# A change to a kernel

A Trainium2 kernel in Tile. Each change is traced through the code before it is run; then its result is given, and at the end why.

## The inputs

From the reference program:

~~~python
D_MODEL = 1024
BATCH = 1
SEQ = 1024
DEPTH = 1
DEC_BATCH = 1
DEC_SEQ = 512
PAST_LEN = 128
HEAD_DIM = 64
N_META = 16
GRID_W = 64
Q_BLOCK = 128
ROPE_THETA = 10000.0
NORM_EPS = 1e-6
MIX_WIDTH = D_MODEL
A_WIDTH = MIX_WIDTH // 2
A_Q_HEADS = A_WIDTH // HEAD_DIM
A_KV_HEADS = A_Q_HEADS // 4
A_GROUP = A_Q_HEADS // A_KV_HEADS
B_WIDTH = MIX_WIDTH - A_WIDTH
B_V_DIM = 2 * HEAD_DIM
B_HEADS = B_WIDTH // B_V_DIM
A_Q_COLS = A_Q_HEADS * HEAD_DIM
A_KV_COLS = A_KV_HEADS * HEAD_DIM
B_QK_COLS = B_HEADS * 2 * HEAD_DIM
B_V_COLS = B_HEADS * B_V_DIM
IN_COLS = A_Q_COLS + 2 * A_KV_COLS + 2 * B_QK_COLS + B_V_COLS
D_FF = ((8 * D_MODEL // 3 + 255) // 256) * 256
CONV_WIDTH = 3
kernel_name = "hymba_gqa_axial_diffattn_convglu_encoder"
_drawn_inputs = setup_inputs
def setup_inputs(seed: int = 0) -> dict:
    key = jax.random.key(seed)
    ks = jax.random.split(key, 20)
    f32 = jnp.float32
    def nrm(k, shape, scale):
        return jax.random.normal(k, shape, f32) * scale
    def gain(k, shape):
        return 1.0 + 0.02 * jax.random.normal(k, shape, f32)
    return {
        "x_prompt": nrm(ks[0], (BATCH, SEQ, D_MODEL), 1.0),
        "x_sample": nrm(ks[1], (DEC_BATCH, DEC_SEQ, D_MODEL), 1.0),
        "meta_tokens": nrm(ks[2], (N_META, D_MODEL), 1.0),
        "g_mix": gain(ks[3], (DEPTH, D_MODEL)),
        "w_in": nrm(ks[4], (DEPTH, D_MODEL, IN_COLS), D_MODEL ** -0.5),
        "g_qnorm_a": gain(ks[5], (DEPTH, HEAD_DIM)),
        "g_knorm_a": gain(ks[6], (DEPTH, HEAD_DIM)),
        "lambda_q1": nrm(ks[7], (DEPTH, HEAD_DIM), 0.1),
        "lambda_k1": nrm(ks[8], (DEPTH, HEAD_DIM), 0.1),
        "lambda_q2": nrm(ks[9], (DEPTH, HEAD_DIM), 0.1),
        "lambda_k2": nrm(ks[10], (DEPTH, HEAD_DIM), 0.1),
        "g_subln": gain(ks[11], (DEPTH, B_V_DIM)),
        "w_out": nrm(ks[12], (DEPTH, MIX_WIDTH, D_MODEL), MIX_WIDTH ** -0.5),
        "g_ffn": gain(ks[13], (DEPTH, D_MODEL)),
        "w_ff_gate": nrm(ks[14], (DEPTH, D_MODEL, D_FF), D_MODEL ** -0.5),
        "w_ff_up": nrm(ks[15], (DEPTH, D_MODEL, D_FF), D_MODEL ** -0.5),
        "conv_w": nrm(ks[16], (DEPTH, CONV_WIDTH, D_FF), CONV_WIDTH ** -0.5),
        "conv_b": nrm(ks[17], (DEPTH, D_FF), 0.01),
        "w_ff_down": nrm(ks[18], (DEPTH, D_FF, D_MODEL), D_FF ** -0.5),
        "g_final": gain(ks[19], (D_MODEL,)),
    }
def setup_inputs(seed=0):
    import zlib
    import numpy as np
    out = dict(_drawn_inputs(seed))
    spreads = {}
    factors = {'g_mix': 3.036,
     'g_qnorm_a': 8.0,
     'g_knorm_a': 8.0,
     'lambda_k1': 178.624,
     'lambda_q2': 7.147,
     'lambda_k2': 8.0,
     'g_subln': 4.719,
     'g_ffn': 3.844,
     'conv_b': 22.421,
     'g_final': 22.745,
     'lambda_q1': 64.0}
    for name, (base, spread) in spreads.items():
        noise = np.random.default_rng([zlib.crc32(name.encode()), seed]).standard_normal(out[name].shape)
        drawn = base * np.exp(spread * noise) if base else spread * noise
        out[name] = __import__('jax').numpy.asarray(drawn.astype(out[name].dtype))
    for name, factor in factors.items():
        out[name] = (out[name] * factor).astype(out[name].dtype)
    return out
~~~

## The kernel

This version passes the check below.

~~~python
from contextlib import ExitStack
import numpy as np
import concourse.bass as bass
import concourse.bacc as bacc
import concourse.tile as tile
from concourse import mybir
from concourse.bass_utils import run_bass_kernel_spmd
from concourse.masks import make_identity
from concourse._compat import with_exitstack
F32 = mybir.dt.float32
F32R = mybir.dt.float32r
AF = mybir.ActivationFunctionType
ALU = mybir.AluOpType
AX = mybir.AxisListType
PSUM = bass.MemoryType.PSUM
DRAM = bass.MemoryType.DRAM
P = 128
D = 1024
KT = D // P
NMETA = 16
HD = 64
DFF = 2816
NFF = DFF // P
EPS = 1e-6
LAM_INIT = 0.2
SEQS = (1024, 512)
GRID_W = 64
THETA = 10000.0
QA, KA, VA, QB, KB, VB = 0, 4, 5, 6, 10, 14
SLOT = {0: 0, 1: 1, 2: 2, 3: 3, 4: 4, 6: 5, 7: 6, 8: 7, 9: 8, 10: 9, 11: 10, 12: 11, 13: 12}
HALVES = np.arange(P).reshape(2, 2, 32).transpose(1, 0, 2).reshape(P)
V_GMIX, V_GFFN, V_GFIN = 0, 8, 16
V_GQ, V_GK, V_GSUB = 24, 25, 26
V_CW = 27
V_CB = V_CW + 3 * NFF
V_LAM = V_CB + NFF
V_N = V_LAM + 4 * HD
def even_chunks(total, cap):
    cnt = -(-total // cap)
    w = -(-total // cnt)
    w += w % 2
    out, c = [], 0
    while c < total:
        out.append((c, min(w, total - c)))
        c += w
    return out
class Ctx:
    pass
class Psum:
    def __init__(self, tc, name, **bufs):
        self.es = ExitStack()
        self.pools = {tag: self.es.enter_context(tc.tile_pool(name=f"{name}_{tag}", bufs=b, space=PSUM,
                                                              reuse_waits="tile"))
                      for tag, b in bufs.items()}
    def tile(self, rows, cols, tag):
        return self.pools[tag].tile([P, 512], F32, name=f"ps_{tag}", tag=tag)[:rows, :cols]
def pool(ctx, g, name, bufs, side):
    return ctx.enter_context(g.tc.tile_pool(name=name, bufs=bufs, side=side, reuse_waits="tile"))
def rsqrt_newton(g, tp, out, src, w):
    nc = g.nc
    v = tp.tile([P, w], F32, name="rs_v", tag="rs_v", bufs=1)
    y = tp.tile([P, w], F32, name="rs_y", tag="rs_y", bufs=1)
    t = tp.tile([P, w], F32, name="rs_t", tag="rs_t", bufs=1)
    nc.vector.tensor_scalar(out=v, in0=src, scalar1=EPS, scalar2=None, op0=ALU.add)
    nc.scalar.activation(y, v, AF.Ln)
    nc.scalar.activation(y, y, AF.Exp, scale=-0.5)
    nc.gpsimd.tensor_tensor(out=t, in0=y, in1=y, op=ALU.mult)
    nc.vector.scalar_tensor_tensor(out=t, in0=t, scalar=-0.5, in1=v, op0=ALU.mult, op1=ALU.mult)
    nc.vector.scalar_tensor_tensor(out=out, in0=t, scalar=1.5, in1=y, op0=ALU.add, op1=ALU.mult)
def split(g, hi, lo, src, lo_engine=None):
    nc = g.nc
    nc.scalar.copy(hi, src)
    (lo_engine or nc.vector).tensor_tensor(out=lo, in0=src, in1=hi.bitcast(F32), op=ALU.subtract)
def mm3(g, ps, whi, wlo, xhi, xlo, start, stop):
    nc = g.nc
    nc.tensor.matmul(ps, lhsT=whi, rhs=xhi, start=start, stop=False)
    nc.tensor.matmul(ps, lhsT=whi, rhs=xlo, start=False, stop=False)
    nc.tensor.matmul(ps, lhsT=wlo, rhs=xhi, start=False, stop=stop)
def dense(g, ps, w, xhi, xlo, c0, cw):
    whi, wlo = w
    for k in range(KT):
        mm3(g, ps, whi[:, k * P:(k + 1) * P], wlo[:, k * P:(k + 1) * P],
            xhi[:, k, c0:c0 + cw], xlo[:, k, c0:c0 + cw], k == 0, k == KT - 1)
def load_weight(g, wp, src, fbufs=2, bufs=2):
    nc = g.nc
    w = wp.tile([P, D], F32, name="w_f", tag="w_f", bufs=fbufs)
    nc.sync.dma_start(out=w, in_=src)
    hi = wp.tile([P, D], F32R, name="w_hi", tag="w_hi", bufs=bufs)
    lo = wp.tile([P, D], F32R, name="w_lo", tag="w_lo", bufs=bufs)
    split(g, hi, lo, w)
    return hi, lo
def projection(ctx, g, s, side):
    nc, tc = g.nc, g.tc
    n = SEQS[s] + NMETA
    chunks = [(c, min(3 * P, n - c)) for c in range(0, n, 3 * P)] if s == 0 else [(0, 2 * P), (2 * P, n - 2 * P)]
    cm = max(w for _, w in chunks)
    xp = pool(ctx, g, f"px{s}", 1, side)
    wp = pool(ctx, g, f"pw{s}", 2, side)
    xhi = xp.tile([P, KT, n], F32R, name="xhi")
    xlo = xp.tile([P, KT, n], F32R, name="xlo")
    rstd = xp.tile([P, n], F32, name="rstd")
    def load_tables(which):
        out = []
        for i in range(2):
            tb = xp.tile([P, n], F32, name="rope", tag="rope", bufs=2)
            nc.sync.dma_start(out=tb, in_=g.rope_in[2 * which + i][:, :n])
            out.append(tb)
        return out
    with tc.tile_pool(name=f"ps{s}", bufs=2, side=side, reuse_waits="tile") as sp:
        acc = sp.tile([P, n], F32, name="acc", bufs=1)
        for k in range(KT):
            x = sp.tile([P, n], F32, name="x", tag="x")
            nc.sync.dma_start(out=x, in_=g.xT[s][k * P:(k + 1) * P, :])
            gk = g.vec[:, V_GMIX + k:V_GMIX + k + 1]
            nc.scalar.activation(xhi[:, k, :], x, AF.Copy, scale=gk)
            nc.vector.scalar_tensor_tensor(out=xlo[:, k, :], in0=x, scalar=gk,
                                           in1=xhi[:, k, :].bitcast(F32), op0=ALU.mult, op1=ALU.subtract)
            if k == 0:
                nc.scalar.activation(acc, x, AF.Square)
            else:
                sq = sp.tile([P, n], F32, name="sq", tag="sq", bufs=1)
                nc.scalar.activation(sq, x, AF.Square)
                nc.gpsimd.tensor_tensor(out=acc, in0=acc, in1=sq, op=ALU.add)
        for c0, cw in chunks:
            ps = g.psum.tile(P, cw, "mm")
            nc.tensor.matmul(ps, lhsT=g.ones_d, rhs=acc[:, c0:c0 + cw], start=True, stop=True)
            rsqrt_newton(g, sp, rstd[:, c0:c0 + cw], ps, cw)
    tp = pool(ctx, g, f"pt{s}", 2, side)
    def tmp(name, w, tag=None, bufs=2, dt=F32):
        return tp.tile([P, cm], dt, name=name, tag=tag or name, bufs=bufs)[:, :w]
    def rotary(j, c0, cw, src, cos, sin):
        u = tmp("u", cw)
        w = tmp("w", cw)
        cc = slice(c0, c0 + cw)
        nc.vector.tensor_tensor(out=u, in0=src, in1=cos[:, cc], op=ALU.mult)
        nc.vector.tensor_tensor(out=w[0:HD], in0=src[HD:P], in1=sin[HD:P, cc], op=ALU.mult)
        nc.vector.tensor_tensor(out=w[HD:P], in0=src[0:HD], in1=sin[0:HD, cc], op=ALU.mult)
        nc.gpsimd.tensor_tensor(out=u, in0=u, in1=w, op=ALU.add)
        hi = tmp("hi", cw, dt=F32R)
        lo = tmp("lo", cw, dt=F32R)
        split(g, hi, lo, u, nc.gpsimd)
        nc.sync.dma_start(out=g.qk[s][SLOT[j], 0, :, cc], in_=hi.bitcast(F32))
        nc.sync.dma_start(out=g.qk[s][SLOT[j], 1, :, cc], in_=lo.bitcast(F32))
    tab = load_tables(0)
    for j in (KA, QA, QA + 1, QA + 2, QA + 3):
        w = load_weight(g, wp, g.w_in[j])
        gn = g.vec[:, V_GK:V_GK + 1] if j == KA else g.vec[:, V_GQ:V_GQ + 1]
        for c0, cw in chunks:
            ps = g.psum.tile(P, cw, "mm")
            dense(g, ps, w, xhi, xlo, c0, cw)
            t = tmp("t", cw)
            nc.vector.tensor_tensor(out=t, in0=ps, in1=rstd[:, c0:c0 + cw], op=ALU.mult)
            sq = tmp("sq", cw, tag="w")
            nc.scalar.activation(sq, t, AF.Square)
            ps = g.psum.tile(P, cw, "mm")
            nc.tensor.matmul(ps, lhsT=g.ones_hd, rhs=sq, start=True, stop=True)
            hn = tmp("hn", cw, bufs=1)
            rsqrt_newton(g, tp, hn, ps, cw)
            nc.vector.scalar_tensor_tensor(out=t, in0=t, scalar=gn, in1=hn, op0=ALU.mult, op1=ALU.mult)
            rotary(j, c0, cw, t, *tab)
            yield 25 * cw
    tab = load_tables(1)
    for j in range(VA, VB + 4):
        if VA < j < VB:
            continue
        w = load_weight(g, wp, g.w_in[j])
        dst = g.v[s][0 if j == VA else 1 + j - VB]
        for c0, cw in chunks:
            ps = g.psum.tile(P, cw, "mm")
            dense(g, ps, w, xhi, xlo, c0, cw)
            t = tmp("t", cw)
            nc.vector.tensor_tensor(out=t, in0=ps, in1=rstd[:, c0:c0 + cw], op=ALU.mult)
            nt = -(-cw // P)
            v = tp.tile([P, 3, 2 * P], F32R, name="v", tag="v")
            ps = g.psum.tile(P, 512, "mm")
            for i in range(nt):
                kw = min(P, cw - i * P)
                nc.tensor.transpose(ps[:kw, i * P:(i + 1) * P], t[:, i * P:i * P + kw], g.ident)
            nf = cw // P
            for i0, i1, kw in ((0, nf, P), (nf, nt, cw - nf * P)):
                if i1 == i0:
                    continue
                pv = ps[:kw, i0 * P:i1 * P].rearrange("p (t c) -> p t c", c=P)
                if j == VA:
                    vv = v[:kw, i0:i1].rearrange("p t (m x c) -> p t m x c", m=2, x=2)
                    pv = pv.rearrange("p t (m c) -> p t m c", m=2)
                    hi, lo = vv[:, :, :, 0, :], vv[:, :, :, 1, :]
                else:
                    hi, lo = v[:kw, i0:i1, 0:P], v[:kw, i0:i1, P:2 * P]
                split(g, hi, lo, pv)
                t0 = c0 // P
                nc.sync.dma_start(out=dst[:kw, t0 + i0:t0 + i1, :], in_=v.bitcast(F32)[:kw, i0:i1, :])
            yield 25 * cw
    for tb in tab:
        nc.gpsimd.tensor_tensor(out=tb, in0=tb, in1=rstd, op=ALU.mult)
    for i in range(4):
        for j in (KB + i, QB + i):
            w = load_weight(g, wp, g.w_in[j])
            for c0, cw in chunks:
                ps = g.psum.tile(P, cw, "mm")
                dense(g, ps, w, xhi, xlo, c0, cw)
                rotary(j, c0, cw, ps, *tab)
                yield 24 * cw
def attention(ctx, g, s, side):
    nc, tc = g.nc, g.tc
    N = SEQS[s]
    n = N + NMETA
    kch = even_chunks(n, 512)
    nch = len(kch)
    ktiles = [(t * P, min(P, n - t * P)) for t in range(-(-n // P))]
    nkt = len(ktiles)
    nf = n // P
    kp = pool(ctx, g, f"ak{s}", 4, side)
    qp = pool(ctx, g, f"aq{s}", 3, side)
    vp = pool(ctx, g, f"av{s}", 2, side)
    pp = pool(ctx, g, f"ap{s}", 9, side)
    ptp = pool(ctx, g, f"apt{s}", 3 if s == 0 else 2, side)
    op = pool(ctx, g, f"ao{s}", 2, side)
    sp = pool(ctx, g, f"as{s}", 8, side)
    def stacked(tl, j, m, first, c0, cw):
        for i, part in enumerate((first, 1 - first)):
            for x in range(2):
                r = 64 * i + 32 * x
                nc.sync.dma_start(out=tl.bitcast(F32)[r:r + 32, :],
                                  in_=g.qk[s][SLOT[j], part, 64 * x + 32 * m:64 * x + 32 * m + 32, c0:c0 + cw])
    def load_q(j, m, b):
        c0, c1 = NMETA + 512 * b - (2 if b == 0 else 0), NMETA + 512 * b + 512
        out = []
        for first in range(2):
            q = qp.tile([P, 514], F32R, name="q", tag=f"q{first}")[:, :c1 - c0]
            stacked(q, j, m, first, c0, c1 - c0)
            out.append(q)
        return out
    def load_k(j, m):
        k = kp.tile([P, n], F32R, name="k", tag="k")
        stacked(k, j, m, 0, 0, n)
        return k
    def load_v(i, w, c0):
        v = vp.tile([P, nkt, 2 * P], F32R, name="v", tag="v")[:, :, :w]
        nc.sync.dma_start(out=v.bitcast(F32)[:, :nf, :], in_=g.v[s][i][:, :nf, c0:c0 + w])
        r = n - nf * P
        nc.sync.dma_start(out=v.bitcast(F32)[:r, nf, :], in_=g.v[s][i][:r, nf, c0:c0 + w])
        return v
    def softmax(q, k):
        M = q[0].shape[-1]
        p = pp.tile([P, n], F32, name="p", tag="p")[:M]
        mx = sp.tile([P, 4], F32, name="mx", tag="mx")[:M]
        for i, (c0, cw) in enumerate(kch):
            ps = g.psum.tile(M, cw, "s")
            nc.tensor.matmul(ps, lhsT=q[0], rhs=k[:, c0:c0 + cw], start=True, stop=False)
            nc.tensor.matmul(ps, lhsT=q[1], rhs=k[:, c0:c0 + cw], start=False, stop=True)
            nc.vector.tensor_scalar(out=p[:, c0:c0 + cw], in0=ps, scalar1=HD ** -0.5, scalar2=-3.0e38,
                                    op0=ALU.mult, op1=ALU.max, accum_out=mx[:, i:i + 1])
        nm = sp.tile([P, 1], F32, name="nm", tag="nm")[:M]
        nc.vector.tensor_reduce(out=nm, in_=mx[:, :nch], axis=AX.X, op=ALU.max, negate=True)
        l = sp.tile([P, 1], F32, name="l", tag="l")[:M]
        nc.scalar.activation(p, p, AF.Exp, bias=nm, accum_out=l)
        r = sp.tile([P, 1], F32, name="r", tag="r")[:M]
        nc.vector.reciprocal(out=r, in_=l)
        return p, r
    def weighted_v(pl, v, diff):
        W = sum(p.shape[0] for p in pl)
        o = g.psum.tile(P, W, "o")
        for i, (k0, kw) in enumerate(ktiles):
            tps = g.psum.tile(kw, W, "t")
            c = 0
            for p in pl:
                M = p.shape[0]
                nc.tensor.transpose(tps[:, c:c + M], p[:, k0:k0 + kw], g.ident[:M, :M])
                c += M
            hi = ptp.tile([P, 512], F32R, name="pt_hi", tag="pt_hi")[:kw, :W]
            lo = ptp.tile([P, 512], F32R, name="pt_lo", tag="pt_lo")[:kw, :W]
            split(g, hi, lo, tps)
            first, last = i == 0, i == nkt - 1
            if diff:
                nc.tensor.matmul(o, lhsT=v[:kw, i, 0:P], rhs=hi, start=first, stop=False)
                nc.tensor.matmul(o, lhsT=v[:kw, i, P:2 * P], rhs=hi, start=False, stop=False)
                nc.tensor.matmul(o, lhsT=v[:kw, i, 0:P], rhs=lo, start=False, stop=last)
            else:
                nc.tensor.matmul(o, lhsT=v[:kw, i, :], rhs=hi, start=first, stop=False)
                nc.tensor.matmul(o, lhsT=v[:kw, i, :], rhs=lo, start=False, stop=last)
            yield 5 * W
        return o, W
    def finish_a(o, W):
        low = op.tile([P, 512], F32, name="o_low", tag="w1", bufs=1)[:HD, :W]
        nc.scalar.copy(low, o[HD:P, :])
        oa = op.tile([P, 512], F32, name="o_a", tag="o")[:HD, :W]
        nc.vector.tensor_tensor(out=oa, in0=o[0:HD, :], in1=low, op=ALU.add)
        return oa
    nblk = N // 512
    for kv in range(2):
        k = load_k(KA, kv)
        v = load_v(0, P, kv * P)
        halo = [sp.tile([P, 8], F32R, name="halo", tag=f"halo{f}", bufs=2) for f in range(2)]
        for i in range(4):
            h = kv * 4 + i
            for b in range(nblk):
                q = load_q(QA + h // 2, h % 2, b)
                off = 0
                if b == 0:
                    off = 2
                    for f in range(2):
                        nc.vector.tensor_copy(halo[f][:, 2 * i:2 * i + 2], q[f].bitcast(F32)[:, 0:2])
                pl = []
                for t in range(4):
                    p, r = softmax([x[:, off + t * P:off + (t + 1) * P] for x in q], k)
                    nc.scalar.activation(p, p, AF.Copy, scale=r)
                    pl.append(p)
                    yield 2 * n
                o, W = yield from weighted_v(pl, v, False)
                oa = finish_a(o, W)
                nc.sync.dma_start(out=g.oT[s][h * HD:(h + 1) * HD, 1 + 512 * b:513 + 512 * b], in_=oa)
        p, r = softmax(halo, k)
        nc.scalar.activation(p, p, AF.Copy, scale=r)
        o, W = yield from weighted_v([p], v, False)
        oa = finish_a(o, W)
        for i in range(4):
            h = kv * 4 + i
            nc.sync.dma_start(out=g.oT[s][h * HD:(h + 1) * HD, 0:1], in_=oa[:, 2 * i + 1:2 * i + 2])
    def diff_block(qs, ks, v, cols):
        pl = []
        for c0, M in cols:
            p0, r0 = softmax([x[:, c0:c0 + M] for x in qs[0]], ks[0])
            p1, r1 = softmax([x[:, c0:c0 + M] for x in qs[1]], ks[1])
            c = sp.tile([P, 1], F32, name="c", tag="c")[:M]
            nc.vector.tensor_tensor(out=c, in0=r1, in1=g.neglam[:M], op=ALU.mult)
            nc.scalar.activation(p1, p1, AF.Copy, scale=c)
            nc.vector.scalar_tensor_tensor(out=p0, in0=p0, scalar=r0, in1=p1, op0=ALU.mult, op1=ALU.add)
            pl.append(p0)
            yield 4 * n
        o, W = yield from weighted_v(pl, v, True)
        ob = op.tile([P, 512], F32, name="o_b", tag="o")[:, :W]
        nc.vector.tensor_copy(ob, o)
        sq = op.tile([P, 512], F32, name="o_sq", tag="w1", bufs=1)[:, :W]
        nc.scalar.activation(sq, ob, AF.Square)
        ms = g.psum.tile(P, W, "o")
        nc.tensor.matmul(ms, lhsT=g.ones_v, rhs=sq, start=True, stop=True)
        rs = op.tile([P, 512], F32, name="o_rs", tag="w1", bufs=1)[:, :W]
        rsqrt_newton(g, op, rs, ms, W)
        nc.vector.scalar_tensor_tensor(out=ob, in0=ob, scalar=g.gsub, in1=rs, op0=ALU.mult, op1=ALU.mult)
        return ob
    for h in range(4):
        ks = [load_k(KB + h, m) for m in range(2)]
        v = load_v(1 + h, 2 * P, 0)
        rows = g.oT[s][512 + h * P:512 + (h + 1) * P]
        for b in range(nblk):
            qs = [load_q(QB + h, m, b) for m in range(2)]
            off = 2 if b == 0 else 0
            ob = yield from diff_block(qs, ks, v, [(off + t * P, P) for t in range(4)])
            nc.sync.dma_start(out=rows[:, 1 + 512 * b:513 + 512 * b], in_=ob)
            if b == 0:
                ob = yield from diff_block(qs, ks, v, [(0, 2)])
                nc.sync.dma_start(out=rows[:, 0:1], in_=ob[:, 1:2])
def ffn(ctx, g, s, side, wside, wp, wb):
    nc, tc = g.nc, g.tc
    N = SEQS[s]
    C = N + 2
    G = 2
    hp = pool(ctx, g, f"fh{s}", 1, side)
    h = hp.tile([P, KT, C], F32, name="h")
    xhi = hp.tile([P, KT, C], F32R, name="xhi")
    xlo = hp.tile([P, KT, C], F32R, name="xlo")
    chunks = even_chunks(C, 400)
    cm = max(w for _, w in chunks)
    def normalise(np_, c0, cw, gcol, emit):
        acc = np_.tile([P, cm], F32, name="acc", tag="acc", bufs=1)[:, :cw]
        for k in range(KT):
            if k == 0:
                nc.scalar.activation(acc, h[:, k, c0:c0 + cw], AF.Square)
            else:
                sq = np_.tile([P, cm], F32, name="sq", tag="t")[:, :cw]
                nc.scalar.activation(sq, h[:, k, c0:c0 + cw], AF.Square)
                nc.gpsimd.tensor_tensor(out=acc, in0=acc, in1=sq, op=ALU.add)
        ps = g.psum.tile(P, cw, "mm")
        nc.tensor.matmul(ps, lhsT=g.ones_d, rhs=acc, start=True, stop=True)
        rstd = np_.tile([P, cm], F32, name="rstd", tag="rstd", bufs=1)[:, :cw]
        rsqrt_newton(g, np_, rstd, ps, cw)
        for k in range(KT):
            t = np_.tile([P, cm], F32, name="t", tag="t")[:, :cw]
            nc.vector.scalar_tensor_tensor(out=t, in0=h[:, k, c0:c0 + cw],
                                           scalar=g.vec[:, gcol + k:gcol + k + 1],
                                           in1=rstd, op0=ALU.mult, op1=ALU.mult)
            emit(k, t)
    with tc.tile_pool(name=f"fm{s}", bufs=3, side=side, reuse_waits="tile") as mp:
        for k in range(KT):
            for c0, cw in chunks:
                real = min(cw, C - 1 - c0)
                m = mp.tile([P, cm], F32, name="m", tag="m")[:, :cw]
                nc.sync.dma_start(out=m[:, :real], in_=g.oT[s][k * P:(k + 1) * P, c0:c0 + real])
                if real < cw:
                    nc.vector.memset(m[:, real:], 0.0)
                split(g, xhi[:, k, c0:c0 + cw], xlo[:, k, c0:c0 + cw], m)
        for j in range(KT):
            w = load_weight(g, wp, g.w_out[j], bufs=wb)
            for c0, cw in chunks:
                real = min(cw, C - 1 - c0)
                res = mp.tile([P, cm], F32, name="res", tag="res")[:, :cw]
                nc.sync.dma_start(out=res[:, :real],
                                  in_=g.xT[s][j * P:(j + 1) * P, NMETA - 1 + c0:NMETA - 1 + c0 + real])
                if real < cw:
                    nc.vector.memset(res[:, real:], 0.0)
                ps = g.psum.tile(P, cw, "mm")
                dense(g, ps, w, xhi, xlo, c0, cw)
                nc.vector.tensor_tensor(out=h[:, j, c0:c0 + cw], in0=ps, in1=res, op=ALU.add)
                yield 24 * cw
    with tc.tile_pool(name=f"fn{s}", bufs=2, side=side, reuse_waits="tile") as np_:
        for c0, cw in chunks:
            normalise(np_, c0, cw, V_GFFN,
                      lambda k, t: split(g, xhi[:, k, c0:c0 + cw], xlo[:, k, c0:c0 + cw], t))
            yield 4 * cw
    yield None
    ap = pool(ctx, g, f"fa{s}", 2, wside)
    centres = even_chunks(N, 510)
    am = max(w for _, w in centres)
    for f0 in range(0, NFF, G):
        grp = list(range(f0, min(f0 + G, NFF)))
        acts = []
        for f in grp:
            wg = load_weight(g, wp, g.w_gate[f], bufs=wb)
            wu = load_weight(g, wp, g.w_up[f], bufs=wb)
            ahi = ap.tile([P, N], F32R, name="a_hi", tag="a_hi", bufs=G + 1)
            alo = ap.tile([P, N], F32R, name="a_lo", tag="a_lo", bufs=G + 1)
            cw3 = [g.vec[:, V_CW + i * NFF + f:V_CW + i * NFF + f + 1] for i in range(3)]
            cb = g.vec[:, V_CB + f:V_CB + f + 1]
            for c0, cw in centres:
                gp = g.psum.tile(P, cw + 2, "mm")
                dense(g, gp, wg, xhi, xlo, c0, cw + 2)
                yield 24 * cw
                a = ap.tile([P, am], F32, name="a", tag="a")[:, :cw]
                nc.scalar.activation(a, gp[:, 1:cw + 1], AF.Identity, scale=cw3[1], bias=cb)
                nc.vector.scalar_tensor_tensor(out=a, in0=gp[:, 0:cw], scalar=cw3[0], in1=a,
                                               op0=ALU.mult, op1=ALU.add)
                nc.vector.scalar_tensor_tensor(out=a, in0=gp[:, 2:cw + 2], scalar=cw3[2], in1=a,
                                               op0=ALU.mult, op1=ALU.add)
                nc.scalar.activation(a, a, AF.Gelu)
                up = g.psum.tile(P, cw, "mm")
                dense(g, up, wu, xhi, xlo, c0 + 1, cw)
                nc.vector.tensor_tensor(out=a, in0=up, in1=a, op=ALU.mult)
                split(g, ahi[:, c0:c0 + cw], alo[:, c0:c0 + cw], a, nc.gpsimd)
                yield 24 * cw
            acts.append((ahi, alo))
        wd = [load_weight(g, wp, g.w_down[f], bufs=wb) for f in grp]
        def down(j, c0, cw):
            ps = g.psum.tile(P, cw, "mm")
            for i, ((ahi, alo), (dhi, dlo)) in enumerate(zip(acts, wd)):
                mm3(g, ps, dhi[:, j * P:(j + 1) * P], dlo[:, j * P:(j + 1) * P],
                    ahi[:, c0:c0 + cw], alo[:, c0:c0 + cw], i == 0, i == len(acts) - 1)
            hs = h[:, j, 1 + c0:1 + c0 + cw]
            nc.vector.tensor_tensor(out=hs, in0=ps, in1=hs, op=ALU.add)
        if grp[-1] < NFF - 1:
            for j in range(KT):
                for c0, cw in even_chunks(N, 512):
                    down(j, c0, cw)
                    yield 3 * len(grp) * cw
        else:
            np_ = pool(ctx, g, f"fo{s}", 2, wside)
            for c0, cw in even_chunks(N, 256):
                for j in range(KT):
                    down(j, c0, cw)
                    yield 3 * len(grp) * cw
                normalise(np_, 1 + c0, cw, V_GFIN,
                          lambda k, t: nc.sync.dma_start(out=g.yT[s][k * P:(k + 1) * P, c0:c0 + cw], in_=t))
                yield 4 * cw
def drain(gen):
    for _ in gen:
        pass
def until_mark(gen):
    for w in gen:
        if w is None:
            return
        yield w
def merge(a, wa, b, wb):
    done = [0.0, 0.0]
    while True:
        i = 0 if b is None or done[0] / wa <= done[1] / wb else 1
        try:
            done[i] += next((a, b)[i]) or 0
        except StopIteration:
            if i == 0:
                break
            b = None
    print("merged", done)
R1, R2, R3 = (1.0, 0.9), (1.0, 0.85), (1.0, 0.5)
@with_exitstack
def trunk_kernel(ctx, tc, g):
    nc = tc.nc
    g.nc, g.tc = nc, tc
    const = ctx.enter_context(tc.tile_pool(name="const", bufs=1))
    dram = ctx.enter_context(tc.tile_pool(name="dram", bufs=1, space=DRAM))
    g.qk, g.v, g.oT = [], [], []
    for s, N in enumerate(SEQS):
        n = N + NMETA
        g.qk.append(dram.tile([13, 2, P, n], F32, name=f"qk{s}"))
        g.v.append(dram.tile([5, P, -(-n // P), 2 * P], F32, name=f"v{s}"))
        g.oT.append(dram.tile([D, N + 1], F32, name=f"oT{s}"))
    nc.scalar.preload_act_table_set("natural_log_exp_and_others")
    g.vec = const.tile([P, V_N], F32, name="vec")
    nc.sync.dma_start(out=g.vec, in_=g.vec_in)
    g.ident = const.tile([P, P], F32, name="ident")
    make_identity(nc, g.ident)
    g.ones_d = const.tile([P, P], F32, name="ones_d")
    nc.vector.memset(g.ones_d, 1.0 / D)
    g.ones_v = const.tile([P, P], F32, name="ones_v")
    nc.vector.memset(g.ones_v, 1.0 / P)
    g.ones_hd = const.tile([P, P], F32, name="ones_hd")
    nc.vector.memset(g.ones_hd, 0.0)
    for r in range(4):
        for c in (r % 2, r % 2 + 2):
            nc.vector.memset(g.ones_hd[r * 32:(r + 1) * 32, c * 32:(c + 1) * 32], 1.0 / HD)
    g.gsub = const.tile([P, 1], F32, name="gsub")
    nc.vector.tensor_scalar(out=g.gsub, in0=g.vec[:, V_GSUB:V_GSUB + 1], scalar1=1.0 - LAM_INIT,
                            scalar2=None, op0=ALU.mult)
    prod = const.tile([P, 2, HD], F32, name="prod")
    dots = const.tile([P, 2], F32, name="dots")
    lv = g.vec[:, V_LAM:].rearrange("p (m x c) -> p m x c", m=2, x=2)
    nc.vector.tensor_tensor(out=prod, in0=lv[:, :, 0, :], in1=lv[:, :, 1, :], op=ALU.mult)
    nc.vector.tensor_reduce(out=dots, in_=prod, axis=AX.X, op=ALU.add)
    nc.scalar.activation(dots, dots, AF.Exp)
    g.neglam = const.tile([P, 1], F32, name="neglam")
    nc.vector.tensor_tensor(out=g.neglam, in0=dots[:, 1:2], in1=dots[:, 0:1], op=ALU.subtract)
    nc.vector.tensor_scalar(out=g.neglam, in0=g.neglam, scalar1=LAM_INIT, scalar2=None, op0=ALU.subtract)
    g.psum = Psum(tc, "psa", mm=2, s=3, t=2, o=1)
    with ExitStack() as es:
        drain(projection(es, g, 1, "right"))
    with ExitStack() as es0:
        p0 = projection(es0, g, 0, "left")
        with ExitStack() as es1:
            merge(attention(es1, g, 1, "right"), R1[0], p0, R1[1])
        drain(p0)
    wp = pool(ctx, g, "fw", 2, "left")
    with ExitStack() as es1:
        f1 = ffn(es1, g, 1, "left", "left", wp, 3)
        with ExitStack() as es0:
            merge(attention(es0, g, 0, "right"), R2[0], f1, R2[1])
        f0 = ffn(ctx, g, 0, "right", "left", wp, 3)
        merge(until_mark(f0), R3[0], f1, R3[1])
        drain(f1)
    g.psum.es.close()
    g.psum = Psum(tc, "psb", mm=8)
    drain(f0)
    g.psum.es.close()
def rope_tables():
    n = SEQS[0] + NMETA
    t = np.arange(SEQS[0])
    inv_a = (THETA ** (-np.arange(0, 32, 2, dtype=np.float64) / 32)).astype(np.float32)
    inv_b = (THETA ** (-np.arange(0, HD, 2, dtype=np.float64) / HD)).astype(np.float32)
    row = (t // GRID_W).astype(np.float32)
    col = (t % GRID_W).astype(np.float32)
    ang_a = np.concatenate([row[:, None] * inv_a[None], col[:, None] * inv_a[None]], axis=1)
    ang_a = np.concatenate([np.zeros((NMETA, 32), np.float32), ang_a], axis=0)
    ang_b = np.arange(n, dtype=np.float32)[:, None] * inv_b[None]
    out = np.empty((4, P, n), np.float32)
    for i, ang in enumerate((ang_a, ang_b)):
        c = np.cos(ang.astype(np.float64)).astype(np.float32).T
        sn = np.sin(ang.astype(np.float64)).astype(np.float32).T
        out[2 * i] = np.concatenate([c] * 4, axis=0)
        out[2 * i + 1] = np.concatenate([sn, sn, -sn, -sn], axis=0)
    return out
def tiles_by_column(w):
    c = w.shape[1]
    return np.ascontiguousarray(w.reshape(KT, P, c // P, P).transpose(2, 1, 0, 3).reshape(c // P, P, D))
def kernel(x_prompt, x_sample, meta_tokens, g_mix, w_in, g_qnorm_a, g_knorm_a, lambda_q1, lambda_k1,
           lambda_q2, lambda_k2, g_subln, w_out, g_ffn, w_ff_gate, w_ff_up, conv_w, conv_b, w_ff_down, g_final):
    f = lambda a: np.asarray(a)
    w_in = f(w_in)[0].copy()
    for j in SLOT:
        w_in[:, j * P:(j + 1) * P] = w_in[:, j * P + HALVES]
    per_k = lambda a: f(a).reshape(KT, P).T
    per_f = lambda a: f(a).reshape(NFF, P).T
    pair = lambda a: np.concatenate([f(a).ravel()] * 2)[HALVES][:, None]
    rep = lambda a: np.broadcast_to(f(a).reshape(1, -1), (P, HD))
    vec = np.concatenate(
        [per_k(g_mix), per_k(g_ffn), per_k(g_final),
         pair(g_qnorm_a), pair(g_knorm_a),
         f(g_subln).reshape(P, 1),
         per_f(f(conv_w)[0, 0]), per_f(f(conv_w)[0, 1]), per_f(f(conv_w)[0, 2]), per_f(conv_b),
         rep(lambda_q1), rep(lambda_k1), rep(lambda_q2), rep(lambda_k2)], axis=1)
    arrays = {"vec": np.ascontiguousarray(vec), "rope": rope_tables(),
              "w_in": tiles_by_column(w_in), "w_out": tiles_by_column(f(w_out)[0]),
              "w_gate": tiles_by_column(f(w_ff_gate)[0]), "w_up": tiles_by_column(f(w_ff_up)[0]),
              "w_down": np.ascontiguousarray(f(w_ff_down)[0].reshape(NFF, P, D))}
    for s, x in enumerate((x_prompt, x_sample)):
        arrays[f"xT{s}"] = np.ascontiguousarray(np.concatenate([f(meta_tokens), f(x)[0]], axis=0).T)
    nc = bacc.Bacc("TRN2", target_bir_lowering=False, num_devices=1)
    t = {k: nc.dram_tensor(k, a.shape, F32, kind="ExternalInput").ap() for k, a in arrays.items()}
    g = Ctx()
    g.vec_in, g.rope_in = t["vec"], t["rope"]
    g.w_in, g.w_out, g.w_gate, g.w_up, g.w_down = (t[k] for k in ("w_in", "w_out", "w_gate", "w_up", "w_down"))
    g.xT = [t["xT0"], t["xT1"]]
    g.yT = [nc.dram_tensor(f"yT{s}", (D, N), F32, kind="ExternalOutput").ap() for s, N in enumerate(SEQS)]
    with tile.TileContext(nc) as tc:
        trunk_kernel(tc, g)
    r = run_bass_kernel_spmd(nc, [arrays], core_ids=[0])
    return tuple(np.ascontiguousarray(r.results[0][f"yT{s}"].T)[None] for s in range(2))
~~~

## The check

Each version is built for the chip and then run in the instruction-level simulator with its race detector on. The run must end, and the outputs must be finite and agree with the reference within bounds. A version can fail by a data race, a semaphore race, a deadlock, NaN or inf, wrong values, a read of memory that it has not written, or a refusal by the build. The simulator fills memory that was never written with NaN and refuses most reads of bytes that still belong to an earlier tile. Tile gives a tile its slot at its first write; tiles of one tag take their slots in the order in which the code first writes them, while other ready work may be reordered; a deadlock over slots is found when the kernel is built.

## Change 1, to the kernel above

~~~diff
--- before.py
+++ after.py
@@ -60,13 +60,12 @@
     nc = g.nc
     v = tp.tile([P, w], F32, name="rs_v", tag="rs_v", bufs=1)
     y = tp.tile([P, w], F32, name="rs_y", tag="rs_y", bufs=1)
-    t = tp.tile([P, w], F32, name="rs_t", tag="rs_t", bufs=1)
     nc.vector.tensor_scalar(out=v, in0=src, scalar1=EPS, scalar2=None, op0=ALU.add)
     nc.scalar.activation(y, v, AF.Ln)
     nc.scalar.activation(y, y, AF.Exp, scale=-0.5)
-    nc.gpsimd.tensor_tensor(out=t, in0=y, in1=y, op=ALU.mult)
-    nc.vector.scalar_tensor_tensor(out=t, in0=t, scalar=-0.5, in1=v, op0=ALU.mult, op1=ALU.mult)
-    nc.vector.scalar_tensor_tensor(out=out, in0=t, scalar=1.5, in1=y, op0=ALU.add, op1=ALU.mult)
+    nc.gpsimd.tensor_tensor(out=out, in0=y, in1=y, op=ALU.mult)
+    nc.vector.scalar_tensor_tensor(out=out, in0=out, scalar=-0.5, in1=v, op0=ALU.mult, op1=ALU.mult)
+    nc.vector.scalar_tensor_tensor(out=out, in0=out, scalar=1.5, in1=y, op0=ALU.add, op1=ALU.mult)
 def split(g, hi, lo, src, lo_engine=None):
     nc = g.nc
     nc.scalar.copy(hi, src)
@@ -109,7 +108,7 @@
     with tc.tile_pool(name=f"ps{s}", bufs=2, side=side, reuse_waits="tile") as sp:
         acc = sp.tile([P, n], F32, name="acc", bufs=1)
         for k in range(KT):
-            x = sp.tile([P, n], F32, name="x", tag="x")
+            x = sp.tile([P, n], F32, name="x", tag="x", bufs=2 if s == 0 else 4)
             nc.sync.dma_start(out=x, in_=g.xT[s][k * P:(k + 1) * P, :])
             gk = g.vec[:, V_GMIX + k:V_GMIX + k + 1]
             nc.scalar.activation(xhi[:, k, :], x, AF.Copy, scale=gk)
@@ -135,7 +134,7 @@
         nc.vector.tensor_tensor(out=u, in0=src, in1=cos[:, cc], op=ALU.mult)
         nc.vector.tensor_tensor(out=w[0:HD], in0=src[HD:P], in1=sin[HD:P, cc], op=ALU.mult)
         nc.vector.tensor_tensor(out=w[HD:P], in0=src[0:HD], in1=sin[0:HD, cc], op=ALU.mult)
-        nc.gpsimd.tensor_tensor(out=u, in0=u, in1=w, op=ALU.add)
+        (nc.gpsimd if s == 0 else nc.vector).tensor_tensor(out=u, in0=u, in1=w, op=ALU.add)
         hi = tmp("hi", cw, dt=F32R)
         lo = tmp("lo", cw, dt=F32R)
         split(g, hi, lo, u, nc.gpsimd)
@@ -351,7 +350,7 @@
             if b == 0:
                 ob = yield from diff_block(qs, ks, v, [(0, 2)])
                 nc.sync.dma_start(out=rows[:, 0:1], in_=ob[:, 1:2])
-def ffn(ctx, g, s, side, wside, wp, wb):
+def ffn(ctx, g, s, side, wside, wp, wb, gb):
     nc, tc = g.nc, g.tc
     N = SEQS[s]
     C = N + 2
@@ -362,15 +361,15 @@
     xlo = hp.tile([P, KT, C], F32R, name="xlo")
     chunks = even_chunks(C, 400)
     cm = max(w for _, w in chunks)
-    def normalise(np_, c0, cw, gcol, emit):
-        acc = np_.tile([P, cm], F32, name="acc", tag="acc", bufs=1)[:, :cw]
-        for k in range(KT):
-            if k == 0:
-                nc.scalar.activation(acc, h[:, k, c0:c0 + cw], AF.Square)
-            else:
-                sq = np_.tile([P, cm], F32, name="sq", tag="t")[:, :cw]
-                nc.scalar.activation(sq, h[:, k, c0:c0 + cw], AF.Square)
-                nc.gpsimd.tensor_tensor(out=acc, in0=acc, in1=sq, op=ALU.add)
+    def add_square(sp, acc, j, c0, cw, eng):
+        hs = h[:, j, c0:c0 + cw]
+        if j == 0:
+            nc.scalar.activation(acc, hs, AF.Square)
+        else:
+            sq = sp.tile([P, cm], F32, name="sq", tag="sq")[:, :cw]
+            nc.scalar.activation(sq, hs, AF.Square)
+            eng.tensor_tensor(out=acc, in0=acc, in1=sq, op=ALU.add)
+    def normalise(np_, acc, c0, cw, gcol, emit):
         ps = g.psum.tile(P, cw, "mm")
         nc.tensor.matmul(ps, lhsT=g.ones_d, rhs=acc, start=True, stop=True)
         rstd = np_.tile([P, cm], F32, name="rstd", tag="rstd", bufs=1)[:, :cw]
@@ -381,6 +380,8 @@
                                            scalar=g.vec[:, gcol + k:gcol + k + 1],
                                            in1=rstd, op0=ALU.mult, op1=ALU.mult)
             emit(k, t)
+    fc = ExitStack()
+    acc = pool(fc, g, f"fc{s}", 1, side).tile([P, C], F32, name="acc")
     with tc.tile_pool(name=f"fm{s}", bufs=3, side=side, reuse_waits="tile") as mp:
         for k in range(KT):
             for c0, cw in chunks:
@@ -402,39 +403,44 @@
                 ps = g.psum.tile(P, cw, "mm")
                 dense(g, ps, w, xhi, xlo, c0, cw)
                 nc.vector.tensor_tensor(out=h[:, j, c0:c0 + cw], in0=ps, in1=res, op=ALU.add)
+                add_square(mp, acc[:, c0:c0 + cw], j, c0, cw, nc.gpsimd)
                 yield 24 * cw
     with tc.tile_pool(name=f"fn{s}", bufs=2, side=side, reuse_waits="tile") as np_:
         for c0, cw in chunks:
-            normalise(np_, c0, cw, V_GFFN,
+            normalise(np_, acc[:, c0:c0 + cw], c0, cw, V_GFFN,
                       lambda k, t: split(g, xhi[:, k, c0:c0 + cw], xlo[:, k, c0:c0 + cw], t))
             yield 4 * cw
+    fc.close()
     yield None
     ap = pool(ctx, g, f"fa{s}", 2, wside)
     centres = even_chunks(N, 510)
-    am = max(w for _, w in centres)
     for f0 in range(0, NFF, G):
         grp = list(range(f0, min(f0 + G, NFF)))
         acts = []
+        gate = ap.tile([P, G, N], F32, name="gate", tag="gate", bufs=gb)
         for f in grp:
             wg = load_weight(g, wp, g.w_gate[f], bufs=wb)
-            wu = load_weight(g, wp, g.w_up[f], bufs=wb)
-            ahi = ap.tile([P, N], F32R, name="a_hi", tag="a_hi", bufs=G + 1)
-            alo = ap.tile([P, N], F32R, name="a_lo", tag="a_lo", bufs=G + 1)
             cw3 = [g.vec[:, V_CW + i * NFF + f:V_CW + i * NFF + f + 1] for i in range(3)]
             cb = g.vec[:, V_CB + f:V_CB + f + 1]
             for c0, cw in centres:
                 gp = g.psum.tile(P, cw + 2, "mm")
                 dense(g, gp, wg, xhi, xlo, c0, cw + 2)
-                yield 24 * cw
-                a = ap.tile([P, am], F32, name="a", tag="a")[:, :cw]
+                a = gate[:, f - f0, c0:c0 + cw]
                 nc.scalar.activation(a, gp[:, 1:cw + 1], AF.Identity, scale=cw3[1], bias=cb)
                 nc.vector.scalar_tensor_tensor(out=a, in0=gp[:, 0:cw], scalar=cw3[0], in1=a,
                                                op0=ALU.mult, op1=ALU.add)
                 nc.vector.scalar_tensor_tensor(out=a, in0=gp[:, 2:cw + 2], scalar=cw3[2], in1=a,
                                                op0=ALU.mult, op1=ALU.add)
-                nc.scalar.activation(a, a, AF.Gelu)
+                yield 24 * cw
+        nc.scalar.activation(gate[:, :len(grp)], gate[:, :len(grp)], AF.Gelu)
+        for f in grp:
+            wu = load_weight(g, wp, g.w_up[f], bufs=wb)
+            ahi = ap.tile([P, N], F32R, name="a_hi", tag="a_hi", bufs=G + 1)
+            alo = ap.tile([P, N], F32R, name="a_lo", tag="a_lo", bufs=G + 1)
+            for c0, cw in centres:
                 up = g.psum.tile(P, cw, "mm")
                 dense(g, up, wu, xhi, xlo, c0 + 1, cw)
+                a = gate[:, f - f0, c0:c0 + cw]
                 nc.vector.tensor_tensor(out=a, in0=up, in1=a, op=ALU.mult)
                 split(g, ahi[:, c0:c0 + cw], alo[:, c0:c0 + cw], a, nc.gpsimd)
                 yield 24 * cw
@@ -455,10 +461,12 @@
         else:
             np_ = pool(ctx, g, f"fo{s}", 2, wside)
             for c0, cw in even_chunks(N, 256):
+                acc = np_.tile([P, 256], F32, name="acc", tag="acc")
                 for j in range(KT):
                     down(j, c0, cw)
+                    add_square(np_, acc, j, 1 + c0, cw, nc.vector)
                     yield 3 * len(grp) * cw
-                normalise(np_, 1 + c0, cw, V_GFIN,
+                normalise(np_, acc, 1 + c0, cw, V_GFIN,
                           lambda k, t: nc.sync.dma_start(out=g.yT[s][k * P:(k + 1) * P, c0:c0 + cw], in_=t))
                 yield 4 * cw
 def drain(gen):
@@ -519,9 +527,11 @@
     g.neglam = const.tile([P, 1], F32, name="neglam")
     nc.vector.tensor_tensor(out=g.neglam, in0=dots[:, 1:2], in1=dots[:, 0:1], op=ALU.subtract)
     nc.vector.tensor_scalar(out=g.neglam, in0=g.neglam, scalar1=LAM_INIT, scalar2=None, op0=ALU.subtract)
-    g.psum = Psum(tc, "psa", mm=2, s=3, t=2, o=1)
+    g.psum = Psum(tc, "psp", mm=8)
     with ExitStack() as es:
         drain(projection(es, g, 1, "right"))
+    g.psum.es.close()
+    g.psum = Psum(tc, "psa", mm=2, s=3, t=2, o=1)
     with ExitStack() as es0:
         p0 = projection(es0, g, 0, "left")
         with ExitStack() as es1:
@@ -529,10 +539,10 @@
         drain(p0)
     wp = pool(ctx, g, "fw", 2, "left")
     with ExitStack() as es1:
-        f1 = ffn(es1, g, 1, "left", "left", wp, 3)
+        f1 = ffn(es1, g, 1, "left", "left", wp, 3, 1)
         with ExitStack() as es0:
             merge(attention(es0, g, 0, "right"), R2[0], f1, R2[1])
-        f0 = ffn(ctx, g, 0, "right", "left", wp, 3)
+        f0 = ffn(ctx, g, 0, "right", "left", wp, 3, 2)
         merge(until_mark(f0), R3[0], f1, R3[1])
         drain(f1)
     g.psum.es.close()
@@ -588,7 +598,7 @@
     g.w_in, g.w_out, g.w_gate, g.w_up, g.w_down = (t[k] for k in ("w_in", "w_out", "w_gate", "w_up", "w_down"))
     g.xT = [t["xT0"], t["xT1"]]
     g.yT = [nc.dram_tensor(f"yT{s}", (D, N), F32, kind="ExternalOutput").ap() for s, N in enumerate(SEQS)]
-    with tile.TileContext(nc) as tc:
+    with tile.TileContext(nc, schedule_with_timeline_sim=True) as tc:
         trunk_kernel(tc, g)
     r = run_bass_kernel_spmd(nc, [arrays], core_ids=[0])
     return tuple(np.ascontiguousarray(r.results[0][f"yT{s}"].T)[None] for s in range(2))
~~~

### Trace

1. Hunks, in order.
 - `rsqrt_newton`: `rs_t` goes, and `out` holds the intermediate.
 - `projection`: `x` gets 4 slots for s=1.
 - `rotary`: the add goes to VectorE for s=1.
 - `ffn`: takes `gb`. `normalise` receives `acc`. `add_square` is new and uses tag `sq`.
 - New pool `fc{s}` on `side` with `acc` [P, C]; `add_square(mp, ...)` runs in the w_out loop; `fc.close()` precedes the mark.
 - `a` (2 slots) becomes `gate` [P, 2, N] with `gb` slots. One Gelu per group; `w_up` is loaded later.
 - Final part: `acc` [P, 256] per chunk, with squares after each `down`.
 - PSUM: `psp` with 8 `mm` banks, closed before `psa`.
 - Calls pass gb 1 and 2. `TileContext` gets `schedule_with_timeline_sim=True`.

2. `rsqrt_newton`. GpSimd writes `out` from `y`, both in SBUF. Does any caller pass PSUM as `out`? `rstd`, `hn` and `rs` are all SBUF; only `src` is PSUM, and VectorE reads it. `rs` and `o_sq` share `w1` with one slot: the first write of `rs` moves from the last instruction to the GpSimd multiply. By then `v` has been read from `ms`, whose matmul had finished reading `sq`. No cycle forms. The value is (-0.5·y²·v + 1.5)·y, as before.

3. `x` with 4 slots at s=1 costs 2 × 2112 bytes more, early, when only the s=1 projection is live. It has ample room. The rotary add has two SBUF inputs, both starting at partition 0, so it is legal on VectorE.

4. PSUM. `psp` uses 8 banks and closes before `psa` takes 2+3+2+1 = 8. The only tag used in `projection` is `mm`. Fits.

5. `gate`. NFF = 22 and G = 2 give 11 full groups, so `gate[:, :2]` is entirely written. For s=1, centres are (0,256),(256,256); for s=0, `even_chunks(1024, 510)` gives widths 342, 342, 340. Each region is written by Identity before Gelu and then by the `up` multiply. With gb=1, does group 1's `gate` wait on something later? Its first write waits for group 0's readers, the splits, which are earlier in code. Weight `w_hi` has 3 slots: `wg`, `wg`, `wu`, `wu`, then two `wd`; each reuse waits on earlier matmuls. `down` holds both `wd` tiles at once, within 3 slots. No slot cycle.

6. `add_square`. At j=0 `acc` is written, then seven adds follow; each `acc` slice covers its own chunk. In the final part cw = 256 matches [P, 256]. `h[:, j, 1+c0:...]` is read after `down` updates it, and this is the last group, so it is final. The sum is right.

7. Pool nesting. For f1 (left) the order is fh1, fc1, fm1 closed, fn1 closed, fc1 closed, fa1: last in, first out. For f0, fh0, fc0, fm0 and fn0 lie on the right after attention has closed, while f1's fa1 stays on the left.

8. Space during attention 0 with f1, in bytes.
 - const: `vec` 371×4 = 1484, four [P,P] tiles 2048, `prod` 512, small tiles; about 4160.
 - fw: (2+3+3)×4096 = 32768.
 - fh1: 3×8×514×4 = 49344.
 - fa1: `gate` 4096 + 6×2048 = 16384 (formerly 2048+12288 = 14336).
 - Attention 0: k 16640, q 12336, v 18432, p 37440, pt 12288, ao now 10240, as about 1408; 108784.
 
 The sum is about 211440. The limit is about 208 KiB (224−16 = 208 KiB = 212992, Trainium skill, "SBUF — State Buffer"). This fits: the 2048 gained by dropping `rs_t` pays for `gate`.

9. Does f1 reach fo1 in that phase? Attention 0 work is 16×31360 + 8×39680 plus halo work of about 17700, so about 837000; f1 gets 0.85 of it, about 711000. f1 before its last group is 98688 + 2056 + 10×73728 = 838024. So fo1 is not open, but fa1 has long been open (it opens at 100744).

10. Next phase: `merge(until_mark(f0), R3[0], f1, R3[1])`. f0 to its mark is 8×1026×24 + 4104 = 201096, so f1 advances about 100500 to about 812000, still inside its ordinary groups. fa1 and fh1 are therefore live throughout f0's fm0.
 - Left with const: 4160 + 32768 + 49344 + 16384 = 102656.
 - fh0: 3×8×1026×4 = 98496.
 - fc0: 1026×4 = 4104.
 - fm0: `even_chunks(1026, 400)` gives w = 342, cm×4 = 1368. Tags `m`, `res` and the new `sq` take the pool's 3 slots each: 9×1368 = 12312.
 - Right: 98496 + 4104 + 12312 = 114912.
 
 Total 217568, which is 4576 above 212992. Slot padding only adds.

11. Is the same sum within the limit before the change? Left 100608; right 98496 with fm0 6×1368 = 8208, or fn0 7×1368 = 9576. The larger total is 208680, so it fits. The growth is 2048 (`gate`) + 4104 (`acc`) + 4104 (`sq` slots) over the fm0 sum of 207312, giving 217568. The two counts agree.

12. Could some pool be gone by then? `es0` with attention 0 is closed and not counted. `es1` (fh1, fa1) closes only after `drain(f1)`. `wp` is in `ctx`. `fc.close()` comes after fm0, so fc0 and fm0 coexist. `sq = sp.tile(..., tag="sq")` names no bufs, so it inherits 3 from `fm{s}`. Nothing closes the excess.

13. Later f0: const 4160 + fw 32768 + fh0 98496 + fa0 (16384+24576) = 176384, plus fo0 about 10936. Fits. The effect of `schedule_with_timeline_sim` is not visible in the printed lines; the Trainium skill does not say.

14. Weighing: data flow, slots and PSUM hold. The one fault is the SBUF total while f0's w_out stage shares memory with f1's gate buffers, over by about 4.5 KiB. It is fixed by shapes and merge weights and is met at build. The forecast is a refusal for lack of space; the remaining doubt is the exact usable size.

Verdict before the run: the build refuses it (chance of passing: 14 in 100).

### Result

The version was refused by the build.

~~~text
ValueError: Not enough space for pool "fm0" with 12.09375 kb per partition, max_allocated=0 in MemoryType.SB. There was 7.375 kb per partition left
  Pool allocated at kernel.py:385
  line 602, in kernel: trunk_kernel(tc, g)
~~~

## Trying a fix

Step 10 found it: `fm0` asks 12.09375 KiB, nine slots of 1368 bytes padded to 1376, against 7.375 KiB left. Even six slots, 8256 bytes, exceed 7552. `m` and `res` serve successive stages, so sharing three slots and giving `sq` two leaves five.

~~~diff
--- before.py
+++ after.py
@@ -367,5 +367,5 @@
             nc.scalar.activation(acc, hs, AF.Square)
         else:
-            sq = sp.tile([P, cm], F32, name="sq", tag="sq")[:, :cw]
+            sq = sp.tile([P, cm], F32, name="sq", tag="sq", bufs=2)[:, :cw]
             nc.scalar.activation(sq, hs, AF.Square)
             eng.tensor_tensor(out=acc, in0=acc, in1=sq, op=ALU.add)
@@ -396,5 +396,5 @@
             for c0, cw in chunks:
                 real = min(cw, C - 1 - c0)
-                res = mp.tile([P, cm], F32, name="res", tag="res")[:, :cw]
+                res = mp.tile([P, cm], F32, name="res", tag="m")[:, :cw]
                 nc.sync.dma_start(out=res[:, :real],
                                   in_=g.xT[s][j * P:(j + 1) * P, NMETA - 1 + c0:NMETA - 1 + c0 + real])
~~~

`fm0` now needs 5 × 1376 = 6880 bytes of 7552, and `fn0` also needs five such slots. `fo1` needs 9376 once `fc0` has returned 4128, leaving 11680. Each `res` waits only for earlier splits or adds, so sharing forms no cycle. Group weights and `w_out` still fit three slots. Doubt remains over later stages that the refusal hid, above all the changed scheduling; a pass is likely. Chance of passing: 87 in 100.

The patched version passed the check.

The run confirms that every pool now fits, and that the check finds no race, slot deadlock or wrong value; the patched version was not run on a chip. The patch cures the fault for the check. It gives up separate slots for `m` and `res`, so early `res` loads may wait for splits, and one slot of `sq` in `fm0` and `fm1`. Neither hunk was tested alone. No other place needs mending.

## Why change 1 failed

The deciding rule: a tag takes its pool's `bufs` slots unless the tile names its own, tiles of one tag share them, and all pools open together must fit in SBUF. It comes from the language of the kernel and shows in the code. Before the change, `fm0` had only tags `m` and `res`, `fc0` did not exist, and `fa1` was 2048 bytes smaller.

On a chip. The build refuses this version, so no program exists and nothing reaches a chip.

The trace in hindsight. The forecast was right. Step 10 decided it, and step 12 holds too: `sq` inherits three slots, and `fc0` and `fm0` coexist. By the message the excess is 4832 bytes, not the trace's 4576: padding accounts for 96 of the 256 bytes between them, 72 in the nine `fm0` slots and 24 in `fc0`, and the printed lines do not show where the other 160 go. The message settles the doubt about the usable size: 7552 bytes were left where the trace's sums leave 7736. Step 13 left the effect of `schedule_with_timeline_sim=True` open; the patched version keeps it and passes, so it does not by itself break the check. The patched version also keeps the code that steps 2 to 7 judged, apart from the two tile lines, and the pass bears out their results on data flow, slots and PSUM.

To carry over. When a change adds a tile tag to a shared pool, count it at the pool's default `bufs` unless the tile names its own, and add up all pools open at that moment, including those of an interleaved generator, with padded slot sizes.
